# A change to a kernel

A Trainium2 kernel in raw Bass. Each change is traced through the code before it is run; then its result is given, and at the end why.

## The inputs

From the reference program:

~~~python
D_MODEL = 1024
BATCH = 1
SEQ = 256
DEPTH = 2
DEC_BATCH = 8
DEC_SEQ = 4
PAST_LEN = 1024
PAGE_SIZE = 128
C_CONV = 512
CONV_W = 31
N_HEADS = 8
N_KV = 2
HG = N_HEADS // N_KV
HEAD_DIM = 64
CMP_LEN = 32
CMP_STRIDE = 16
CMP_HID = 64
SLC_BLK = 64
N_SEL = 16
WINDOW = 512
ROPE_THETA = 10000.0
WIN_QBLK = 128
SLC_QBLK = 64
D_FF = ((-(-8 * D_MODEL // 3) + 255) // 256) * 256
ALPHA = (2.0 * DEPTH) ** 0.25
BETA = (8.0 * DEPTH) ** -0.25
LN_EPS = 1e-5
MASK_VALUE = -1e30
FORCE_SCORE = 1e4
KV_W = N_KV * HEAD_DIM
SPLIT_SIZES = (C_CONV, C_CONV, N_HEADS * HEAD_DIM, KV_W, KV_W, KV_W, KV_W, KV_W, KV_W, 3 * N_HEADS, D_MODEL, D_MODEL)
D_IN = sum(SPLIT_SIZES)
SCALE = HEAD_DIM ** -0.5
kernel_name = 'hybrid_conformer_nsa_decode_step'
~~~

The reference program's inputs, by name, type and shape:

~~~text
x_prompt: float32 [1, 256, 1024]
x_sample: float32 [8, 4, 1024]
cache_cmp_k: float32 [2, 80, 128, 2, 64]
cache_cmp_v: float32 [2, 80, 128, 2, 64]
cache_slc_k: float32 [2, 80, 128, 2, 64]
cache_slc_v: float32 [2, 80, 128, 2, 64]
state_win_k: float32 [2, 8, 512, 2, 64]
state_win_v: float32 [2, 8, 512, 2, 64]
state_conv: float32 [2, 8, 30, 512]
page_table: int32 [8, 8]
w_in: float32 [2, 1024, 4376]
cmp_pe_k: float32 [2, 32, 64]
cmp_w1_k: float32 [2, 32, 64, 64]
cmp_w2_k: float32 [2, 64, 64]
cmp_pe_v: float32 [2, 32, 64]
cmp_w1_v: float32 [2, 32, 64, 64]
cmp_w2_v: float32 [2, 64, 64]
conv_w: float32 [2, 31, 512]
conv_b: float32 [2, 512]
conv_ln_g: float32 [2, 512]
conv_ln_b: float32 [2, 512]
w_conv_out: float32 [2, 512, 1024]
w_attn_out: float32 [2, 512, 1024]
w_o: float32 [2, 1024, 1024]
ln1_g: float32 [2, 1024]
ln1_b: float32 [2, 1024]
w_gate: float32 [2, 1024, 2816]
w_up: float32 [2, 1024, 2816]
w_down: float32 [2, 2816, 1024]
ln2_g: float32 [2, 1024]
ln2_b: float32 [2, 1024]
~~~

## The kernel

This version passes the check below. Parts that the changes do not touch are left out, as marked.

~~~python
from contextlib import ExitStack
import numpy as np
import concourse.bass as bass
from concourse import mybir
F32 = mybir.dt.float32
F32R = mybir.dt.float32r
I32 = mybir.dt.int32
ALU = mybir.AluOpType
ACT = mybir.ActivationFunctionType
AX = mybir.AxisListType.X
P = 128
DEPTH, D_MODEL, SEQ, DEC_B, DEC_T = 2, 1024, 256, 8, 4
TOK = SEQ + DEC_B * DEC_T
TOKX = TOK + 2
# ... lines 15 to 26 left out
KD = D_MODEL // P
KC = C_CONV // P
KF = D_FF // P
NCMP_P = (SEQ - CMP_LEN) // STRIDE + 1
NCMP_S = (PAST + DEC_T - CMP_LEN) // STRIDE + 1
PAGES = PAST // PAGE
HALF = SEQ // P
TAIL = CONV_W - 1
CH_IN = 8 + 6 + 4 + 16
CH_MIX = KD
CH_WO = KD
# ... lines 38 to 40 left out
O_MIX = CH_IN
O_WO = O_MIX + 2 * KD
O_GU = O_WO + KD
O_DOWN = O_GU + 2 * KF
OUTS = O_DOWN + KD
SLOTS = 3
PAIRS = 3
AHEAD = SLOTS + PAIRS
EARLY = 18
FIRST_GU = CH_IN + CH_MIX + CH_WO
LEAD = EARLY + PAIRS
PG_SLOTS = 3
SMALL = {}
# ... lines 54 to 56 left out
    SMALL[_n] = slice(_at, _at + _w)
# ... lines 58 to 61 left out
for _n, _w in [("ident", P), ("turn", P), ("mean_c", P), ("group", P), ("cos", TOK), ("sin", TOK),
               ("causal", 2 * P), ("cmp_mask", HALF * 16), ("seen", HALF), ("new_mask", 2 * NEW), ("win_mask", 4),
               ("head", 8), ("spread", 2 * P), ("own_kv", 2), ("block", 14), ("masked", 14)]:
# ... lines 65 to 71 stand in the diff
def make_constants():
# ... lines 73 to 107 left out
def decoder_kernel(nc, xT, consts, page_table, weights, small, w1, w2, cmp_pages, slc_pages, win, past_u,
                   yT, kv_out, p_conv_out, s_conv_out, win_out):
    with ExitStack() as ctx:
        def tile(name, *free):
            return ctx.enter_context(nc.sbuf_tensor(name, [P] + list(free), F32))
        class Signal:
            def __init__(self, name, per_layer, unit=1, ahead=True):
                self.ahead = ahead
                self.sem, self.per_layer, self.unit, self.name = ctx.enter_context(nc.semaphore(name)), per_layer, unit, name
                self.count = 0
            def __call__(self, layer, k):
                assert (-self.per_layer if self.ahead else 0) < k <= self.per_layer, (self.name, k)
                return self.sem, layer * (self.per_layer * self.unit) + (self.per_layer * self.ahead + k) * self.unit
            def up(self, instruction):
                self.count += 1
                instruction.then_inc(self.sem, self.unit)
                return self.count
            def begin(self, eng):
                eng.sem_inc(self.sem, self.per_layer * self.unit)
            def end(self):
                assert self.count == self.per_layer, (self.name, self.count, self.per_layer)
        x_hi = ctx.enter_context(nc.sbuf_tensor("x_hi", [P, KD, TOKX], F32R))
        x_lo = ctx.enter_context(nc.sbuf_tensor("x_lo", [P, KD, TOKX], F32R))
        res = tile("res", KD * TOK)
        sq = tile("sq", KD * TOK)
# ... lines 133 to 140 left out
        resv = res[:, :].rearrange("p (k t) -> p k t", k=KD)
        sqv = sq[:, :].rearrange("p (k t) -> p k t", k=KD)
        u_p = tile("u_p", KC, TAIL + TOK)
# ... lines 144 to 149 left out
        nsa_hi = ctx.enter_context(nc.sbuf_tensor("nsa_hi", [P, KD, 24], F32R))
        nsa_lo = ctx.enter_context(nc.sbuf_tensor("nsa_lo", [P, KD, 24], F32R))
        conv_hi = nc.alloc_sbuf_tensor_at("conv_hi", [P, KC, TOK], F32R, offset=hid_at + 4 * 2 * KD * TOK)
        conv_lo = nc.alloc_sbuf_tensor_at("conv_lo", [P, KC, TOK], F32R, offset=nc.sbuf_base)
        u_s = tile("u_s", KC, DEC_B, TAIL + DEC_T)
# ... lines 155 to 160 stand in the diff
        k_raw = sq[:, 0:2 * TOK].rearrange("p (c t) -> p c t", c=2)
# ... lines 162 to 169 left out
        xc = sq[:, 576:1120].rearrange("p (a s n) -> p a s n", a=2, s=8)
# ... lines 171 to 179 left out
        rstd = sig_u[:, 1]
        sums = sig_u[:, 0]
        mean_sb = sqv[:, 1]
# ... lines 183 to 188 stand in the diff
        unit_top, unit_share, unit_total = tile("unit_top", 2, 8), tile("unit_share", 2, 8), tile("unit_total", 2, 8)
        imp = tile("imp", 2, 16)
# ... lines 191 to 196 stand in the diff
        w2_sb = tile("w2_sb", 2, 64)
        wch = tile("wch", SLOTS, 8, P)
        w_hi = ctx.enter_context(nc.sbuf_tensor("w_hi", [P, PAIRS, 8, P], F32R))
# ... lines 200 to 205 stand in the diff
        bank = [ctx.enter_context(nc.psum_tensor("proj%d" % i, [P, 512], F32)) for i in range(2)]
        ps_s = ctx.enter_context(nc.psum_tensor("ps_s", [P, 2, 512], F32))
        ps_w = ctx.enter_context(nc.psum_tensor("ps_w", [P, 512], F32))
        ps_t = ctx.enter_context(nc.psum_tensor("ps_t", [P, 2, 512], F32))
        ps_o = ctx.enter_context(nc.psum_tensor("ps_o", [P, 512], F32))
        ps_m = ps_t[:, 0, :]
# ... lines 212 to 215 left out
        seed_ps, mean_ps, square_ps = ps_o[:, 0:TOK], ps_s[:, 0, 0:TOK], ps_s[:, 1, 0:TOK]
# ... lines 217 to 228 stand in the diff
        pe_emb = [s(n).rearrange("p (c w) -> p c w", c=KD) for n in ("pek", "pev")]
# ... lines 230 to 237 left out
        kv_stored = Signal("kv_stored", 1, 16)
        conv_stored = Signal("conv_stored", 2, 16)
        win_stored = Signal("win_stored", 2, 16)
        out_done = Signal("out_done", OUTS)
# ... lines 242 to 259 left out
        out_read = [Signal("out_read%d" % i, OUTS // 2) for i in range(2)]
        ACT_ORDER, DVE_ORDER, POOL_ORDER = 256, 512, 64
        act_order = Signal("act_order", ACT_ORDER)
# ... lines 263 to 269 left out
        x_hi_ready = Signal("x_hi_ready", 3 * KD)
# ... lines 271 to 278 left out
        sd_ready = Signal("sd_ready", 3)
        swish_ready = Signal("swish_ready", 1)
        gexp1 = Signal("gexp1", 2)
        gwin_ready = Signal("gwin_ready", 2)
        gexp2 = Signal("gexp2", 2)
        gpt_act = Signal("gpt_act", 2)
        uexp = Signal("uexp", 8)
        upt_ready = Signal("upt_ready", 8)
        ax_ready = Signal("ax_ready", 4)
        x_ready = Signal("x_ready", 2 * KD)
        ffn_tanh = Signal("ffn_tanh", KF)
        dve_order = Signal("dve_order", DVE_ORDER)
# ... lines 291 to 301 left out
        normed = Signal("normed", 10)
        nsa_ready = Signal("nsa_ready", 1)
        x_lo_ready = Signal("x_lo_ready", 3 * KD)
# ... lines 305 to 314 left out
        spread_read = Signal("spread_read", 1)
        gneg1 = Signal("gneg1", 2)
        gimp = Signal("gimp", 2)
        gneg2 = Signal("gneg2", 2)
        gp_ready = Signal("gp_ready", 2)
        gpt_dve = Signal("gpt_dve", 2)
        gcopy_ready = Signal("gcopy_ready", 2)
        gm_read = Signal("gm_read", 2)
        go_ready = Signal("go_ready", 2)
        us_read = Signal("us_read", 8)
        uneg = Signal("uneg", 8)
        up_ready = Signal("up_ready", 8)
# ... lines 327 to 336 stand in the diff
        carrier_sp = ctx.enter_context(nc.semaphore("carrier_sp"))
        y_stored = ctx.enter_context(nc.semaphore("y_stored"))
# ... lines 339 to 379 left out
        block = ctx.enter_context(nc.Block())
        @block.sync
        def _(sp):
            for sig in chunk_in + [small_in, w1_in]:
                sig.begin(sp)
            def wait_alone(sem, value):
                sp.wait_ge(sem, value)
                sp.sem_inc(carrier_sp, 1)
# ... lines 388 to 419 left out
            def lead(layer, first):
                for j in range(LEAD):
                    load_chunk(layer, j)
                    if j == 0 and first:
# ... lines 424 to 431 stand in the diff
                    if j == SLOTS and first:
                        sp.wait_ge(table_in, 16)
# ... lines 434 to 474 left out
            body(DEPTH - 1, False)
# ... lines 476 to 482 stand in the diff
            sp.wait_ge(*conv_stored(DEPTH - 1, 2))
            sp.wait_ge(*win_stored(DEPTH - 1, 2))
        @block.gpsimd
        def _(pool):
# ... lines 487 to 508 left out
            lo_ready.count = 0
# ... lines 510 to 516 stand in the diff
                    return w.unsqueeze(2).unsqueeze(3).broadcast_to([P, KC, DEC_B, DEC_T])
                def do(i):
                    pool.wait_ge(*pool_order(layer, pool_order.up(i)))
# ... lines 520 to 523 left out
                        do(nc.gpsimd.tensor_tensor(out, out, tap_s[:], ALU.add))
# ... lines 525 to 530 stand in the diff
                for n in range(EARLY + PAIRS, CHUNKS):
# ... lines 532 to 541 left out
        def _(pe):
# ... lines 543 to 547 left out
            def start_out(layer, o):
# ... lines 549 to 572 stand in the diff
            def down(layer, n):
                ps = start_out(layer, O_DOWN + n)
# ... lines 575 to 620 left out
            def features_end(layer, which, step):
# ... lines 622 to 626 left out
                if step == 1:
                    pe.wait_ge(*squared(layer, 2 + 6 * which + 5))
                    mm(square_ps, k("mean_c"), sqv[:, KD - 2], start=False, stop=False)
                    pe.wait_ge(*block_shifted(layer, which, KD - 1))
                    stat_done.up(mm(mean_ps, k("mean_c"), resv[:, KD - 1], start=False, stop=True))
# ... lines 632 to 640 stand in the diff
                    pe.wait_ge(*xc_ready(layer, 1))
                    pe.wait_ge(*upt_ready(layer, 0))
# ... lines 643 to 782 left out
            def group_turn(layer, gr):
                pe.wait_ge(*gcopy_ready(layer, gr + 1))
# ... lines 785 to 795 stand in the diff
                    last = mm(dst, nsa_hi[:, kb], x_lo[:, kb, 0:TOK], start=False, stop=kb == KD - 1)
# ... lines 797 to 804 left out
                def turn(i):
                    o = (10, 12, 14, 15, 16, 17)[i]
# ... lines 807 to 812 stand in the diff
                    turned.up(mm(turn_ps[i][:, 0:TOK], k("turn"), src, start=True, stop=True))
# ... lines 814 to 900 left out
# ... lines 901 to 932 stand in the diff
                signal, count = last_use(user)
                act.wait_ge(*signal(layer, count - back * signal.per_layer))
                hi_ready.up(nc.scalar.activation(w_hi[:, n % PAIRS].rearrange("p k n -> p (k n)"),
                                                 wch[:, n % SLOTS].rearrange("p k n -> p (k n)"), ACT.Copy))
            def do(out, in_, func, sig=None, wait=True, **kw):
                i = nc.scalar.activation(out, in_, func, **kw)
                sig = sig or act_order
                n = sig.up(i)
                if wait:
                    act.wait_ge(*sig(now["layer"], n))
            def read_out(o, out, func, wait=False, **kw):
                act.wait_ge(*out_done(now["layer"], o + 1))
                i = nc.scalar.activation(out, bank[o % 2][:, 0:TOK], func, **kw)
                i.then_inc(out_read[o % 2].sem, 1)
# ... lines 947 to 1000 left out
            def features_square(layer, which, n):
                act.wait_ge(*block_shifted(layer, which, 2 * n if n < 2 else n + 2))
                if n < 2:
                    do((sqv[:, 0:2], second_squares)[n], resv[:, 2 * n:2 * n + 2], ACT.Square, squared, wait=False)
                else:
                    do((third_squares[:, 0], third_squares[:, 1], sqv[:, KD - 2], sqv[:, KD - 1])[n - 2], resv[:, n + 2], ACT.Square,
# ... lines 1007 to 1019 stand in the diff
# ... lines 1020 to 1055 left out
            def load_page(layer, i, j):
                slot = i % PG_SLOTS
                if j == 0:
                    user, back = before(i, 8, PG_SLOTS)
                    sig, count = page_user(user)
                    act.wait_ge(*sig(layer, count - back * sig.per_layer))
                    act.sem_inc(carrier_act, 1)
                page = act.value_load(table[0:1, bass.ds((i % 4) * 2 * PAGES + j, 1)], min_val=0, max_val=POOL - 1)
                act.dma_start(pg[:, slot, bass.ds(j, 1)], cmp_pages[bass.ds(layer, 1), bass.ds(page, 1)].rearrange(
                    "a b p n -> p (a b) n")).then_inc(pages_in[slot].sem, 16)
# ... lines 1066 to 1072 left out
            with layers(act) as layer:
# ... lines 1074 to 1085 left out
                def fill_out():
# ... lines 1087 to 1100 stand in the diff
                for o, dst in zip(range(8, 18), [kv[:, KCR], kv[:, VCR], k_raw[:, 0], kv[:, VSL], k_raw[:, 1], kv[:, VWI]]
# ... lines 1102 to 1140 left out
                fill_out()
# ... lines 1142 to 1148 stand in the diff
                do(sq[:, 0:KC * TOK], conv.rearrange("p k t -> p (k t)"), ACT.Tanh, swish_ready)
# ... lines 1150 to 1203 left out
                for which in range(2):
# ... lines 1205 to 1233 left out
                    else:
                        high_part(layer, FIRST_GU + PAIRS)
                        for i in range(KF):
# ... lines 1237 to 1241 left out
                            if i:
                                high_part(layer, FIRST_GU + 2 * i + PAIRS)
# ... lines 1244 to 1250 stand in the diff
                            do(hid_hi[:, i], product_ps, ACT.Copy, hid_hi_ready, wait=False)
                        do(warm[:], eps[:, 0:1], ACT.Sqrt, wait=False)
                        n = SEED
# ... lines 1254 to 1299 stand in the diff
                if wait:
                    dve.wait_ge(*sig(now["layer"], n))
            def read_out(o, i, wait=True):
                i.then_inc(out_read[o % 2].sem, 1)
                if wait:
                    dve.wait_ge(*out_read[o % 2](now["layer"], o // 2 + 1))
            def convolve(n):
                for _ in range(n):
                    c, tap = next(now["taps"])
                    so_far, in_ = tap_ps[:, c % 2], u_p[:, c, tap:tap + SEQ]
                    out = conv[:, c, 0:SEQ] if tap == CONV_W - 1 else so_far
                    if tap or c >= 2:
                        dve.wait_ge(*dve_order(now["layer"], now["tap_at"][c if tap else c - 2]))
                    if tap:
                        i = v.scalar_tensor_tensor(out=out, in0=in_, scalar=conv_w[:, c, tap:tap + 1], in1=so_far, op0=ALU.mult, op1=ALU.add)
                    else:
                        i = v.tensor_scalar(out, in_, conv_w[:, c, 0:1], s("conv_b")[:, c:c + 1], ALU.mult, ALU.add)
                    if (c, tap) == (KC - 1, CONV_W - 1):
                        do(i, conv_ready)
                    else:
                        do(i, wait=False)
                        now["tap_at"][c] = dve_order.count
# ... lines 1322 to 1368 left out
            def scale(two):
                do(v.tensor_tensor(two, two, rstd.unsqueeze(1).broadcast_to([P, 2, TOK]), ALU.mult), normed, wait=False)
# ... lines 1371 to 1375 left out
            def features_in(layer, which, low):
# ... lines 1377 to 1383 left out
                for n in range(KD):
# ... lines 1385 to 1408 left out
                    if n == 6:
                        do(v.tensor_tensor(sums, sum_ps, resv[:, 6], ALU.add), sum_ready)
# ... lines 1411 to 1417 stand in the diff
                dve.wait_ge(*stat_done(layer, 3 * which + 5))
                do(v.scalar_tensor_tensor(out=out, in0=square_ps, scalar=0.5, in1=sqv[:, 0], op0=ALU.mult, op1=ALU.subtract), var_ready)
            def center(c):
# ... lines 1421 to 1443 stand in the diff
                pr, pc = unit_probs(u)
# ... lines 1445 to 1498 left out
                do(v.scalar_tensor_tensor(out=imp[:, 0, 0:14], in0=ps_g[:, 0:14], scalar=share[:, 0:1], in1=k("block"), op0=ALU.is_equal, op1=ALU.mult))
                do(v.tensor_reduce(share[:, 1:2], imp[:, 0, 0:14], AX, ALU.max))
                do(v.scalar_tensor_tensor(out=drop[:, 1:15], in0=k("block"), scalar=share[:, 1:2], in1=k("masked"), op0=ALU.is_equal, op1=ALU.mult))
# ... lines 1502 to 1535 left out
            with layers(dve) as layer:
# ... lines 1537 to 1561 stand in the diff
                do(v.tensor_scalar(x_hi[:, :, TOK:TOK + 1], g1, -1.0, None, ALU.mult), wait=False)
                do(v.tensor_copy(x_hi[:, :, TOK + 1:TOKX], b1))
# ... lines 1564 to 1574 stand in the diff
# ... lines 1575 to 1582 left out
                    do(v.tensor_tensor(dst, src, k("cos"), ALU.mult))
# ... lines 1584 to 1681 left out
                def add_x(n):
                    blocks = slice(2 * n, 2 * n + 2)
# ... lines 1684 to 1690 stand in the diff
                    if n:
                        dve.wait_ge(*mixed_ready(layer, n))
# ... lines 1693 to 1698 left out
                low_mixed(KD - 1)
# ... lines 1700 to 1711 stand in the diff
                def unshift(o, sums_at, out):
                    dve.wait_ge(*out_done(layer, o + 1))
                    do(v.tensor_copy(sums_at, bank[o % 2][:, TOK:TOKX]))
                    read_out(o, v.scalar_tensor_tensor(out=out, in0=mean_sb, scalar=sums_at[:, 0:1], in1=bank[o % 2][:, 0:TOK],
# ... lines 1716 to 1721 stand in the diff
                    if i == 0:
                        dve.wait_ge(*sd_ready(layer, 2))
# ... lines 1724 to 1733 left out
                    dve.wait_ge(*ffn_tanh(layer, i + 1))
                    do(v.scalar_tensor_tensor(out=both, in0=tanh_ps, scalar=1.0, in1=gate_n, op0=ALU.add, op1=ALU.mult))
# ... lines 1736 to 1749 stand in the diff
# ... lines 1750 to 1819 left out
~~~

## The check

Each version is built for the chip and then run in the instruction-level simulator with its race detector on. The run must end, and the outputs must be finite and agree with the reference within bounds. A version can fail by a data race, a semaphore race, a deadlock, NaN or inf, wrong values, a read of memory that it has not written, or a refusal by the build. The simulator fills memory that was never written with NaN and refuses most reads of bytes that still belong to an earlier tile.

## Change 1, to the kernel above

~~~diff
--- before.py
+++ after.py
@@ -65,7 +65,8 @@
     CONST[_n] = slice(_at, _at + _w)
     _at += _w
 N_CONST = _at
-STEADY = {"norm": 29, "block": 2}
+RAW = 2 * KC
+ACT_PAGES = {o: 2 if o < 10 else 1 for o in range(6, EARLY)}
 def unit_of(u):
     return u // HALF, u % HALF
 C_WIN, C_NW, C_CMP, C_NS, C_SLC, C_END = 0, 512, 544, 608, 640, 1664
@@ -155,6 +156,8 @@
         sig_u = tile("sig_u", 2, TOK)
         attn_hi, attn_lo = (nc.alloc_sbuf_tensor_at("attn_" + n, [P, HG, TOK], F32R, offset=nc.sbuf_base + i * 4 * HG * TOK)
                             for i, n in enumerate(("hi", "lo")))
+        xr_hi = nc.alloc_sbuf_tensor_at("xr_hi", [P, KD, TOKX], F32R, offset=nc.sbuf_base)
+        xr_lo_a = nc.alloc_sbuf_tensor_at("xr_lo_a", [P, 5, TOKX], F32R, offset=nc.sbuf_base + 4 * KD * TOKX)
         q_raw = tile("q_raw", HG, TOK)
         q_rot = tile("q_rot", HG, TOK)
         group_rows = sq[:, 13 * P:14 * P]
@@ -183,6 +186,7 @@
         shifted_g, normed_g, gate_n, both = q_raw[:, 0], q_raw[:, 1], q_raw[:, 2], q_raw[:, 3]
         shifted_u = q_rot[:, 0]
         sd = sqv[:, 2]
+        rstd_sb = sqv[:, 4]
         sums_of = tile("sums_of", 3, 2)
         alpha_gb = tile("alpha_gb", 2 * KD)
         top = tile("top", 8)
@@ -191,6 +195,7 @@
         drop = tile("drop", 16)
         eps = tile("eps", 1)
         warm = tile("warm", 1)
+        gb2 = tile("gb2", 2 * KD)
         cst = tile("cst", N_CONST)
         vp_cmp = cst[:, CONST["spread"]][:, 0:P]
         sm = tile("sm", N_SMALL)
@@ -200,6 +205,7 @@
         w_lo = ctx.enter_context(nc.sbuf_tensor("w_lo", [P, PAIRS, 8, P], F32R))
         tap_s = res[:, KD * TOK - KC * NEW:].rearrange("p (c b t) -> p c b t", c=KC, b=DEC_B)
         hid_lo = nc.alloc_sbuf_tensor_at("hid_lo", [P, KF, TOK], F32R, offset=nc.sbuf_base + 4 * 2 * PAGES * 2 * P)
+        xr_lo_b = nc.alloc_sbuf_tensor_at("xr_lo_b", [P, 3, TOKX], F32R, offset=nc.sbuf_base + 4 * (2 * PAGES * 2 * P + KF * TOK))
         pg = tile("pg", PG_SLOTS, 2 * PAGES, 2 * P)
         wn = tile("wn", 4, 2 * WINDOW)
         table = ctx.enter_context(nc.sbuf_tensor("table", [1, DEC_B * PAGES], I32))
@@ -217,12 +223,15 @@
         sum_ps = ps_w[:, 0:TOK]
         mixed_ps = [ps_s[:, 0, 0:TOK], ps_s[:, 1, 0:TOK], ps_t[:, 0, 0:TOK], ps_t[:, 1, 0:TOK]]
         second_squares, third_squares = ps_t[:, :, 0:TOK], ps_s[:, :, 0:TOK]
+        fixed_ps, gate_ps = ps_t[:, 0, 0:TOK], ps_t[:, 1, 0:TOK]
         rstd_ps, tanh_ps, up_ps, product_ps = ps_w[:, 0:TOK], ps_o[:, 0:TOK], ps_g[:, 0:TOK], ps_s[:, 1, 0:TOK]
         SEED = KD // 2
         def k(name):
             return cst[:, CONST[name]]
         def s(name):
             return sm[:, SMALL[name]]
+        def xr_lo(c):
+            return xr_lo_a[:, c] if c < 5 else xr_lo_b[:, c - 5]
         conv_w = s("conv_w").rearrange("p (c w) -> p c w", c=KC)
         nsa = s("nsa").rearrange("p (c w) -> p c w", c=KD)
         w1_sb = gate_b.rearrange("p k t -> p (k t)")[:, 0:2 * KD * P].rearrange("p (a c w) -> p a c w", a=2, c=KD)
@@ -327,10 +336,19 @@
         uo_ready = Signal("uo_ready", 8)
         mixed_ready = Signal("mixed_ready", KD)
         half_centered = Signal("half_centered", 2)
+        raw_hi_ready = Signal("raw_hi_ready", KD)
+        raw_lo_ready = Signal("raw_lo_ready", KD)
+        sm_free = Signal("sm_free", 1)
+        rstd_ready = Signal("rstd_ready", 1)
+        rstd_copied = Signal("rstd_copied", 1)
+        gate_fixed = Signal("gate_fixed", KC)
+        gate_tanh = Signal("gate_tanh", KC)
+        u_taken = Signal("u_taken", KC)
         x_in = [ctx.enter_context(nc.semaphore(f"x_in{half}")) for half in range(2)]
         first_hi = ctx.enter_context(nc.semaphore("first_hi"))
         const_in = ctx.enter_context(nc.semaphore("const_in"))
         table_in = ctx.enter_context(nc.semaphore("table_in"))
+        mean_zero = ctx.enter_context(nc.semaphore("mean_zero"))
         zeroed = ctx.enter_context(nc.semaphore("zeroed"))
         carrier_pe = ctx.enter_context(nc.semaphore("carrier_pe"))
         carrier_act = ctx.enter_context(nc.semaphore("carrier_act"))
@@ -424,8 +442,8 @@
                         for half in range(2):
                             blocks = slice(half * KD // 2, (half + 1) * KD // 2)
                             sp.dma_start(resv[:, blocks], xT[:, blocks]).then_inc(x_in[half], 16)
-                    if j == (SLOTS - 1 if first else SLOTS + 1):
-                        wait_alone(*x_ready(layer, 0))
+                    if j == (SLOTS - 1 if first else 0):
+                        wait_alone(*sm_free(layer, 0))
                         small_in.up(sp.dma_start(sm[:], small[bass.ds(layer, 1)].rearrange("a p n -> p (a n)")))
                         if first:
                             load_past(layer)
@@ -476,7 +494,7 @@
             for j in range(PAIRS):
                 load_chunk(DEPTH, j, DEPTH - 1)
             for c in range(0, KD, 2):
-                sp.wait_ge(*x_ready(DEPTH - 1, KD + c + 2))
+                sp.wait_ge(*x_ready(DEPTH, c + 2))
                 sp.dma_start(yT[:, c:c + 2], resv[:, c:c + 2]).then_inc(y_stored, 16)
             sp.wait_ge(y_stored, 16 * KD // 2)
             sp.wait_ge(*kv_stored(DEPTH - 1, 1))
@@ -510,7 +528,8 @@
             with layers(pool) as layer:
                 for n in range(PAIRS, EARLY + PAIRS):
                     low_part(layer, n)
-                pool.wait_ge(*out_read[1](layer, KC))
+                pool.wait_ge(*u_taken(layer, KC))
+                pool.wait_ge(*x_lo_ready(layer, KD))
                 pool.wait_ge(*small_in(layer, 1))
                 out = conv[:, :, SEQ:TOK].rearrange("p c (b t) -> p c b t", b=DEC_B)
                 def tap_weight(w):
@@ -525,6 +544,7 @@
                 conv_s_ready.up(nc.gpsimd.tensor_tensor(out, out, tap_weight(s("conv_b")), ALU.add))
                 def center_half():
                     pool.wait_ge(*mean_copied(layer, 2))
+                    pool.wait_ge(*raw_lo_ready(layer, KD))
                     for c in range(SEED, KD, 2):
                         two = resv[:, c:c + 2]
                         half_centered.up(nc.gpsimd.tensor_tensor(two, two, mean_sb.unsqueeze(1).broadcast_to([P, 2, TOK]), ALU.subtract))
@@ -549,24 +569,24 @@
                 assert o == state["out"]
                 state["out"] += 1
                 pe.wait_ge(*out_read[o % 2](layer, o // 2))
-                return bank[o % 2][:, 0:TOKX if O_GU <= o < O_DOWN else TOK]
+                return bank[o % 2][:, 0:TOKX if O_GU <= o < O_DOWN or o < RAW else TOK]
             def project_x(layer, o, j, first):
                 x = (mix_hi, mix_lo) if O_WO <= o < O_GU else (x_hi, x_lo)
-                n = TOKX if O_GU <= o < O_DOWN else TOK
+                n = TOKX if O_GU <= o < O_DOWN or o < RAW else TOK
                 ps = start_out(layer, o)
                 pe.wait_ge(*lo_ready(layer, j + 1))
                 hi, lo = w_hi[:, j % PAIRS], w_lo[:, j % PAIRS]
                 for kb in range(KD):
+                    if o == 0:
+                        pe.wait_ge(*raw_lo_ready(layer, kb + 1 - KD))
                     if first is not None:
                         pe.wait_ge(*x_lo_ready(layer, first + kb + 1))
+                    x_h, x_l = (xr_hi[:, kb], xr_lo(kb)) if o < RAW else (x[0][:, kb], x[1][:, kb])
                     if o in (EARLY - 2, EARLY - 1):
                         compress_rows(layer, o - (EARLY - 2), kb)
-                    mm(ps, hi[:, kb], x[0][:, kb, 0:n], start=kb == 0, stop=False)
-                    mm(ps, lo[:, kb], x[0][:, kb, 0:n], start=False, stop=False)
-                    last = mm(ps, hi[:, kb], x[1][:, kb, 0:n], start=False, stop=kb == KD - 1)
-                    if first == -KD and kb < KD - 1:
-                        for _ in range(STEADY["block"]):
-                            mm(ps_m[:, 0:TOK], hi[:, kb], x_hi[:, kb, 0:TOK], start=True, stop=True)
+                    mm(ps, hi[:, kb], x_h[:, 0:n], start=kb == 0, stop=False)
+                    mm(ps, lo[:, kb], x_h[:, 0:n], start=False, stop=False)
+                    last = mm(ps, hi[:, kb], x_l[:, 0:n], start=False, stop=kb == KD - 1)
                     if o == O_GU:
                         features_end(layer, 0, kb)
                 out_done.up(last)
@@ -632,9 +652,6 @@
                 if step == 2:
                     pe.wait_ge(*squared(layer, 2 + 6 * which + 6))
                     stat_done.up(mm(square_ps, k("mean_c"), sqv[:, KD - 1], start=False, stop=True))
-            def keep_busy(n):
-                for _ in range(n):
-                    mm(ps_m[:, 0:P], k("mean_c"), k("cos")[:, 0:P], start=True, stop=True)
             def compress_rows(layer, c, sp_):
                 if c == 0 and sp_ == 0:
                     pe.wait_ge(*w1_in(layer, 2))
@@ -785,11 +802,12 @@
                 gout_turned.up(pe.transpose(ps_o[:, P:2 * P], group_rows, k("ident")))
             with layers(pe) as layer:
                 state["out"] = 0
-                for o in range(8):
-                    project_x(layer, o, o, -KD if o == 0 else None)
+                for o in range(RAW):
+                    project_x(layer, o, o, None)
                 pe.wait_ge(*nsa_ready(layer, 1))
                 pe.wait_ge(*uo_ready(layer, 0))
                 for kb in range(KD):
+                    pe.wait_ge(*x_lo_ready(layer, kb + 1))
                     dst = ps_o[0:24, 0:TOK]
                     mm(dst, nsa_hi[:, kb], x_hi[:, kb, 0:TOK], start=kb == 0, stop=False)
                     mm(dst, nsa_lo[:, kb], x_hi[:, kb, 0:TOK], start=False, stop=False)
@@ -807,6 +825,7 @@
                     pe.wait_ge(*out_read[o % 2](layer, o // 2 + 1))
                     if i == 0:
                         pe.wait_ge(*gates_read(layer, 1))
+                        pe.wait_ge(*u_taken(layer, KC))
                     if i >= 2:
                         pe.wait_ge(*roped(layer, i - 1))
                     src = k_raw[:, i] if i < 2 else q_raw[:, i - 2]
@@ -901,32 +920,31 @@
                 for n in range(KD):
                     branch_out(layer, KD + n)
                 for n in range(KD):
-                    project_x(layer, O_WO + n, CH_IN + CH_MIX + n, 0 if n == 0 else None)
+                    project_x(layer, O_WO + n, CH_IN + CH_MIX + n, KD if n == 0 else None)
                     if n == SEED:
                         features_seed(layer, 0)
                 for n in range(2 * KF):
-                    project_x(layer, O_GU + n, FIRST_GU + n, KD if n == 0 else None)
+                    project_x(layer, O_GU + n, FIRST_GU + n, 2 * KD if n == 0 else None)
                 for n in range(KD):
                     down(layer, n)
                     if n == SEED:
                         features_seed(layer, 1)
                 for step in range(3):
                     features_end(layer, 1, step)
-                keep_busy(STEADY["norm"])
             for sig in (out_done, down_used, gates_turned, gout_turned, gates_done, turned, v_turned, h_done, w2_done, stat_done, spread_done, gm_done, gs_done,
                         gsum_done, gt_done, gpv_done, us_done, ut_done, upv_done):
                 sig.end()
         @block.scalar
         def _(act):
             owned = (act_order, conv_hi_ready, attn_hi_ready, hid_hi_ready, gates_act, hi_ready, x_hi_ready, gates_read, xc_ready, v_ready, h1_ready, hsq_ready, hth_ready, cmp_ready, squared, mean_squared, mean_copied, sd_ready,
-                     swish_ready, gexp1, gwin_ready, gexp2, gpt_act, uexp, upt_ready, ax_ready, x_ready, ffn_tanh)
+                     swish_ready, gexp1, gwin_ready, gexp2, gpt_act, uexp, upt_ready, ax_ready, x_ready, ffn_tanh, raw_hi_ready, rstd_copied, gate_tanh)
             for sig in owned + (out_read[0], out_read[1], kv_stored, conv_stored, win_stored):
                 sig.begin(act)
             act.dma_start(table[:], page_table).then_inc(table_in, 16)
             now = {}
             def first_high(c):
                 act.wait_ge(x_in[c // (KD // 2)], 16)
-                nc.scalar.activation(x_hi[:, c, 0:TOK], resv[:, c], ACT.Copy).then_inc(first_hi, 1)
+                nc.scalar.activation(xr_hi[:, c, 0:TOK], resv[:, c], ACT.Copy).then_inc(first_hi, 1)
             def high_part(layer, n):
                 user, back = before(n, CHUNKS, PAIRS)
                 act.wait_ge(*chunk_in[n % SLOTS](layer, n // SLOTS + 1))
@@ -1007,13 +1025,22 @@
                        squared, wait=False)
             def features_high(layer, c):
                 do(x_hi[:, c, 0:TOK], resv[:, c], ACT.Copy, x_hi_ready, wait=False, scale=s("g1")[:, c:c + 1])
+            def features_raw(layer, c):
+                do(xr_hi[:, c, 0:TOK], resv[:, c], ACT.Copy, raw_hi_ready, wait=False, scale=gb2[:, c:c + 1])
+            def affine(layer, pair):
+                act.wait_ge(*normed(layer, pair + 1))
+                for c in (2 * pair, 2 * pair + 1):
+                    do(resv[:, c], resv[:, c], ACT.Identity, x_ready, wait=False, scale=gb2[:, c:c + 1], bias=gb2[:, KD + c:KD + c + 1])
+            def features_rounded(layer, pair):
+                for c in (2 * pair, 2 * pair + 1):
+                    act.wait_ge(*x_ready(layer, c + 1))
+                    do(x_hi[:, c, 0:TOK], resv[:, c], ACT.Copy, x_hi_ready, wait=False)
             def features_root(layer, which):
                 act.wait_ge(*stat_done(layer, 3 * which + 4))
                 do(sqv[:, 0], mean_ps, ACT.Square, mean_squared, wait=False, scale=0.5)
                 do(mean_sb, mean_ps, ACT.Copy, mean_copied, wait=False, scale=0.5)
                 act.wait_ge(*var_ready(layer, which + 1))
-                deviation = rstd if which else sd
-                do(deviation, deviation, ACT.Sqrt, sd_ready, bias=eps[:, 0:1])
+                do(sd, sd, ACT.Sqrt, sd_ready, bias=eps[:, 0:1])
             def unit_act(layer, u, part):
                 n = P * (unit_of(u)[1] + 1)
                 pr, pc = unit_probs(u)
@@ -1087,14 +1114,37 @@
                     fill_high(fill_read())
                 def chunk_read(o):
                     high_part(layer, o + PAIRS)
-                    if EARLY - 2 * PAGES <= o:
-                        load_page(layer, 2, o - (EARLY - 2 * PAGES))
-                for n in range(KC):
+                    for j in range(ACT_PAGES.get(o, 0)):
+                        load_page(layer, 2, j + sum(ACT_PAGES[p] for p in ACT_PAGES if p < o))
+                def gate(n):
+                    act.wait_ge(*gate_fixed(layer, n + 1))
                     if n >= 2:
-                        act.wait_ge(*out_read[1](layer, n - 1))
-                    read_out(2 * n, sig_u[:, n % 2], ACT.Tanh, scale=0.5)
-                    chunk_read(2 * n)
-                    chunk_read(2 * n + 1)
+                        act.wait_ge(*u_taken(layer, n - 1))
+                    do(sig_u[:, n % 2], gate_ps, ACT.Tanh, gate_tanh, wait=False, scale=0.5, bias=sums_of[:, 2, n % 2:n % 2 + 1])
+                act.wait_ge(*rstd_ready(layer, 0))
+                do(rstd_sb, rstd_ps, ACT.Copy, rstd_copied, wait=False)
+                act.wait_ge(*out_done(layer, 1))
+                chunk_read(0)
+                affine(layer, 0)
+                gate(0)
+                features_rounded(layer, 0)
+                act.wait_ge(*out_done(layer, 2))
+                chunk_read(1)
+                affine(layer, 1)
+                features_rounded(layer, 1)
+                chunk_read(2)
+                affine(layer, 2)
+                gate(1)
+                features_rounded(layer, 2)
+                chunk_read(3)
+                affine(layer, 3)
+                features_rounded(layer, 3)
+                chunk_read(4)
+                gate(2)
+                chunk_read(5)
+                chunk_read(6)
+                gate(3)
+                chunk_read(7)
                 act.wait_ge(*gates_done(layer, 1))
                 do(gates_f[0:24], ps_o[0:24, 0:TOK], ACT.Tanh, gates_act, scale=0.5)
                 act.wait_ge(*kv_stored(layer, 0))
@@ -1142,7 +1192,7 @@
                 conv_root(layer)
                 do(warm[:], eps[:, 0:1], ACT.Exp, wait=False)
                 group_act(layer, 0, 0)
-                act.wait_ge(*normed(layer, 2))
+                act.wait_ge(*normed(layer, 6))
                 for c in range(KC):
                     do(conv[:, c], conv[:, c], ACT.Identity, scale=half_gb[:, c:c + 1], bias=half_gb[:, KC + c:KC + c + 1], wait=c == KC - 1)
                 fill_out()
@@ -1244,7 +1294,7 @@
                             high_part(layer, FIRST_GU + 2 * i + PAIRS + 1)
                             if 2 <= i < 2 + KD:
                                 c = i - 2
-                                act.wait_ge(*normed(layer, 3 + c // 2))
+                                act.wait_ge(*normed(layer, 7 + c // 2))
                                 do(resv[:, c], resv[:, c], ACT.Identity, x_ready, scale=alpha_gb[:, c:c + 1],
                                    bias=alpha_gb[:, KD + c:KD + c + 1], wait=False)
                             act.wait_ge(*hid_ready(layer, i + 1))
@@ -1254,46 +1304,55 @@
                         for c in range(CH_DOWN - 1):
                             if n < KD - 1 and 8 * c + 7 >= KF * (n + 1) + 8:
                                 if n == SEED:
-                                    features_square(layer, 1, 0)
-                                    features_square(layer, 1, 1)
+                                    act.wait_ge(*sm_free(layer, 1))
+                                    act.wait_ge(*kv_stored(layer, 1))
+                                    for pair in range(2):
+                                        features_square(layer, 1, pair)
+                                        features_raw(layer, 2 * pair)
+                                        features_raw(layer, 2 * pair + 1)
                                 features_square(layer, 1, n - 2)
+                                features_raw(layer, n)
                                 n += 1
                             j = CHUNKS - CH_DOWN + PAIRS + c
                             high_part(*((layer, j) if j < CHUNKS else (layer + 1, j - CHUNKS)))
                         assert n == KD - 1
                         features_square(layer, 1, n - 2)
+                        features_raw(layer, n)
                         features_root(layer, 1)
                         high_part(layer + 1, 2)
-                        gn, bn = s("g2"), s("b2")
-                        for c in range(KD):
-                            if c % 2 == 0:
-                                act.wait_ge(*normed(layer, 7 + c // 2))
-                            do(resv[:, c], resv[:, c], ACT.Identity, x_ready, scale=gn[:, c:c + 1], bias=bn[:, c:c + 1], wait=False)
-                            if c:
-                                act.wait_ge(*x_ready(layer, KD + c))
-                                do(x_hi[:, c - 1, 0:TOK], resv[:, c - 1], ACT.Copy, x_hi_ready, wait=False)
-                        act.wait_ge(*x_ready(layer, 2 * KD))
-                        do(x_hi[:, KD - 1, 0:TOK], resv[:, KD - 1], ACT.Copy, x_hi_ready, wait=True)
                         do(warm[:], eps[:, 0:1], ACT.Tanh, wait=False)
                 act.sem_inc(act_order.sem, ACT_ORDER - act_order.count)
                 act_order.count = ACT_ORDER
             for sig in owned:
                 sig.end()
+            now["layer"] = DEPTH
+            act_order.count = x_ready.count = 0
+            for pair in range(KD // 2):
+                affine(DEPTH, pair)
         @block.vector
         def _(dve):
             v = nc.vector
             owned = (dve_order, conv_lo_ready, attn_lo_ready, hid_lo_ready, nsa_ready, x_lo_ready, x_sum, conv_ready, roped, qs_ready, hs_ready, hin_ready, hg_ready, centered, shifted, var_ready, sum_ready, square_sum_ready, normed, conv_act, gate_normed, hid_ready,
-                     spread_read, gneg1, gm_read, gimp, gneg2, gp_ready, gpt_dve, gcopy_ready, go_ready, us_read, uneg, up_ready, uo_ready, mixed_ready)
+                     spread_read, gneg1, gm_read, gimp, gneg2, gp_ready, gpt_dve, gcopy_ready, go_ready, us_read, uneg, up_ready, uo_ready, mixed_ready, raw_lo_ready, sm_free, rstd_ready, gate_fixed, u_taken)
             for sig in owned:
-                if sig is not x_lo_ready:
+                if sig not in (raw_lo_ready, rstd_ready):
                     sig.begin(dve)
-            dve.sem_inc(x_lo_ready.sem, 2 * KD)
+            now = {"layer": 0}
+            v.memset(mean_ps, 0.0)
+            v.memset(rstd_ps, 1.0).then_inc(rstd_ready.sem, 1)
+            v.memset(gb2[:, 0:KD], 1.0)
+            v.memset(gb2[:, KD:2 * KD], 0.0)
+            v.memset(mean_sb, 0.0).then_inc(mean_zero, 1)
+            dve.wait_ge(mean_zero, 1)
+            zero = mean_sb[:, 0:2 * KD].rearrange("p (k n) -> p k n", n=2)
+            v.tensor_copy(xr_hi[:, :, TOK:TOKX], zero)
+            v.tensor_copy(xr_lo_a[:, :, TOK:TOKX], zero[:, 0:5])
+            v.tensor_copy(xr_lo_b[:, :, TOK:TOKX], zero[:, 5:KD])
             for c in range(KD):
                 dve.wait_ge(x_in[c // (KD // 2)], 16)
                 dve.wait_ge(first_hi, c + 1)
-                v.tensor_tensor(x_lo[:, c, 0:TOK], resv[:, c], x_hi[:, c, 0:TOK].bitcast(F32), ALU.subtract).then_inc(x_lo_ready.sem, 1)
+                v.tensor_tensor(xr_lo(c)[:, 0:TOK], resv[:, c], xr_hi[:, c, 0:TOK].bitcast(F32), ALU.subtract).then_inc(raw_lo_ready.sem, 1)
             dve.wait_ge(zeroed, 1)
-            now = {}
             def do(i, sig=None, wait=True):
                 sig = sig or dve_order
                 n = sig.up(i)
@@ -1411,7 +1470,10 @@
                         squares_in(third_squares, 4)
                         do(v.tensor_tensor(sqv[:, 0], sqv[:, 0], sqv[:, 1], ALU.add), square_sum_ready)
                         low(3)
-                for c in range(4, KD):
+                        if which:
+                            low(4)
+                            low(5)
+                for c in range(6 if which else 4, KD):
                     low(c)
             def take_variance(layer, which, out):
                 dve.wait_ge(*mean_copied(layer, which + 1))
@@ -1421,23 +1483,15 @@
                 two = resv[:, c:c + 2]
                 do(v.scalar_tensor_tensor(out=two, in0=mean_ps.unsqueeze(1).broadcast_to([P, 2, TOK]), scalar=-0.5, in1=two,
                                           op0=ALU.mult, op1=ALU.add))
-            def features_norm(layer, low):
-                take_variance(layer, 1, rstd)
-                center(0)
-                dve.wait_ge(*sd_ready(layer, 3))
-                do(v.reciprocal(rstd, rstd))
-                scale(resv[:, 0:2])
-                center(2)
-                scale(resv[:, 2:4])
-                low(0)
-                low(1)
-                dve.wait_ge(*half_centered(layer, 1))
-                scale(resv[:, 4:6])
-                low(2)
-                dve.wait_ge(*half_centered(layer, 2))
-                scale(resv[:, 6:8])
-                for c in range(3, KD):
-                    low(c)
+            def norm_pair(layer, pair, copied=True):
+                two = resv[:, 2 * pair:2 * pair + 2]
+                if pair < 2:
+                    center(2 * pair)
+                else:
+                    dve.wait_ge(*half_centered(layer, pair - 3))
+                if pair == 0 and copied:
+                    dve.wait_ge(*rstd_copied(layer, 1))
+                do(v.tensor_tensor(two, two, rstd_ps.unsqueeze(1).broadcast_to([P, 2, TOK]), ALU.mult), normed, wait=False)
             def unit_first(layer, u):
                 t = unit_of(u)[1]
                 n = P * (t + 1)
@@ -1537,25 +1591,55 @@
                 now["layer"] = layer
                 dve.wait_ge(*past_in(layer, 1))
                 dve.wait_ge(*conv_stored(layer, 0))
+                def unshift_raw(o, sums_at):
+                    dve.wait_ge(*out_done(layer, o + 1))
+                    do(v.tensor_copy(sums_at, bank[o % 2][:, TOK:TOKX]))
+                    read_out(o, v.scalar_tensor_tensor(out=fixed_ps, in0=mean_sb, scalar=sums_at[:, 0:1], in1=bank[o % 2][:, 0:TOK],
+                                                       op0=ALU.mult, op1=ALU.add))
+                def fix_gate(c):
+                    unshift_raw(2 * c, sums_of[:, 0])
+                    do(v.tensor_scalar(sums_of[:, 2, c % 2:c % 2 + 1], sums_of[:, 0, 1:2], 0.5, None, ALU.mult), wait=False)
+                    do(v.tensor_tensor(gate_ps, fixed_ps, rstd_sb, ALU.mult), gate_fixed)
                 def take_u(c):
-                    dve.wait_ge(*out_read[0](layer, c + 1))
+                    unshift_raw(2 * c + 1, sums_of[:, 1])
+                    do(v.tensor_tensor(fixed_ps, fixed_ps, rstd_sb, ALU.mult))
+                    dve.wait_ge(*gate_tanh(layer, c + 1))
                     su = sig_u[:, c % 2]
                     do(v.tensor_scalar(su, su, 0.5, 0.5, ALU.mult, ALU.add))
-                    o = 2 * c + 1
-                    dve.wait_ge(*out_done(layer, o + 1))
-                    do(v.tensor_tensor(u_p[:, c, TAIL:TAIL + SEQ], bank[1][:, 0:SEQ], su[:, 0:SEQ], ALU.mult), wait=False)
-                    read_out(o, v.tensor_tensor(u_s[:, c, :, TAIL:], bank[1][:, SEQ:TOK].rearrange("p (b t) -> p b t", b=DEC_B),
-                                                su[:, SEQ:TOK].rearrange("p (b t) -> p b t", b=DEC_B), ALU.mult))
+                    bias = sums_of[:, 1, 1:2]
+                    do(v.scalar_tensor_tensor(out=u_p[:, c, TAIL:TAIL + SEQ], in0=fixed_ps[:, 0:SEQ], scalar=bias, in1=su[:, 0:SEQ],
+                                              op0=ALU.add, op1=ALU.mult), wait=False)
+                    do(v.scalar_tensor_tensor(out=u_s[:, c, :, TAIL:], in0=fixed_ps[:, SEQ:TOK].rearrange("p (b t) -> p b t", b=DEC_B),
+                                              scalar=bias, in1=su[:, SEQ:TOK].rearrange("p (b t) -> p b t", b=DEC_B),
+                                              op0=ALU.add, op1=ALU.mult), u_taken)
+                def low_features(c):
+                    dve.wait_ge(*x_hi_ready(layer, c + 1))
+                    do(v.tensor_tensor(x_lo[:, c, 0:TOK], resv[:, c], x_hi[:, c, 0:TOK].bitcast(F32), ALU.subtract), x_lo_ready, wait=False)
                 now["taps"] = iter([(c, tap) for c0 in (0, 2) for tap in range(CONV_W) for c in (c0, c0 + 1)])
                 now["tap_at"] = {}
+                dve.wait_ge(*raw_lo_ready(layer, 0))
+                norm_pair(layer, 0)
+                fix_gate(0)
+                norm_pair(layer, 1)
                 take_u(0)
+                norm_pair(layer, 2)
+                fix_gate(1)
+                norm_pair(layer, 3)
                 take_u(1)
+                for c in range(4):
+                    low_features(c)
+                fix_gate(2)
+                for c in range(4, KD):
+                    low_features(c)
+                take_u(2)
                 dve.wait_ge(*small_in(layer, 1))
                 for c in range(2):
                     do(v.tensor_copy(xc[:, c, :, 32:34], pe_emb[c]), wait=False)
                 nsa_f = s("nsa").rearrange("p (c w) -> p c w", c=KD)
                 do(v.tensor_copy(nsa_hi[:], nsa_f))
                 do(v.tensor_tensor(nsa_lo[:], nsa_f, nsa_hi[:].bitcast(F32), ALU.subtract), nsa_ready)
+                fix_gate(3)
+                take_u(3)
                 do(v.tensor_scalar(half_gb[:], sm[:, SMALL["cg"].start:SMALL["cb"].stop], 0.5, None, ALU.mult))
                 do(v.tensor_scalar(alpha_gb[:], sm[:, SMALL["g1"].start:SMALL["b1"].stop], ALPHA, None, ALU.mult))
                 g1, b1 = s("g1").unsqueeze(2), s("b1").unsqueeze(2)
@@ -1564,11 +1648,7 @@
                 do(v.scalar_tensor_tensor(out=x_lo[:, :, TOK:TOK + 1], in0=g1, scalar=-1.0, in1=x_hi[:, :, TOK:TOK + 1].bitcast(F32),
                                           op0=ALU.mult, op1=ALU.subtract), wait=False)
                 do(v.tensor_tensor(x_lo[:, :, TOK + 1:TOKX], b1, x_hi[:, :, TOK + 1:TOKX].bitcast(F32), ALU.subtract), wait=False)
-                convolve(8)
-                take_u(2)
-                convolve(10)
-                take_u(3)
-                convolve(26)
+                convolve(44)
                 dve.wait_ge(const_in, 16)
                 dve.wait_ge(*gates_read(layer, 1))
                 do(v.tensor_scalar(gates[:], gates[:], 0.5, 0.5, ALU.mult, ALU.add))
@@ -1684,7 +1764,7 @@
                     do(v.tensor_tensor(resv[:, blocks], x_hi[:, blocks, 0:TOK].bitcast(F32), x_lo[:, blocks, 0:TOK].bitcast(F32), ALU.add),
                        x_sum, wait=False)
                 def low_mixed(c):
-                    dve.wait_ge(*x_hi_ready(layer, c + 1))
+                    dve.wait_ge(*x_hi_ready(layer, KD + c + 1))
                     do(v.tensor_tensor(mix_lo[:, c], mixed_ps[c % 4], mix_hi[:, c].bitcast(F32), ALU.subtract), x_lo_ready, wait=False)
                 for n in range(KD):
                     o = O_MIX + KD + n
@@ -1700,12 +1780,23 @@
                 for n in range(4):
                     add_x(n)
                 def low_shifted(c):
-                    dve.wait_ge(*x_hi_ready(layer, KD + c + 1))
+                    dve.wait_ge(*x_hi_ready(layer, 2 * KD + c + 1))
                     do(v.scalar_tensor_tensor(out=x_lo[:, c, 0:TOK], in0=resv[:, c], scalar=s("g1")[:, c:c + 1],
                                               in1=x_hi[:, c, 0:TOK].bitcast(F32), op0=ALU.mult, op1=ALU.subtract), x_lo_ready, wait=False)
-                def low_features(c):
-                    dve.wait_ge(*x_hi_ready(layer, 2 * KD + c + 1))
-                    do(v.tensor_tensor(x_lo[:, c, 0:TOK], resv[:, c], x_hi[:, c, 0:TOK].bitcast(F32), ALU.subtract), x_lo_ready, wait=False)
+                def low_raw(c):
+                    dve.wait_ge(*raw_hi_ready(layer, c + 1))
+                    do(v.scalar_tensor_tensor(out=xr_lo(c)[:, 0:TOK], in0=resv[:, c], scalar=gb2[:, c:c + 1],
+                                              in1=xr_hi[:, c, 0:TOK].bitcast(F32), op0=ALU.mult, op1=ALU.subtract), raw_lo_ready, wait=False)
+                def raw_columns():
+                    dve.wait_ge(*kv_stored(layer, 1))
+                    g2, b2 = gb2[:, 0:KD].unsqueeze(2), gb2[:, KD:2 * KD].unsqueeze(2)
+                    do(v.tensor_scalar(xr_hi[:, :, TOK:TOK + 1], g2, -1.0, None, ALU.mult), wait=False)
+                    do(v.tensor_copy(xr_hi[:, :, TOK + 1:TOKX], b2))
+                    for lo, blocks in ((xr_lo_a, slice(0, 5)), (xr_lo_b, slice(5, KD))):
+                        do(v.scalar_tensor_tensor(out=lo[:, :, TOK:TOK + 1], in0=g2[:, blocks], scalar=-1.0,
+                                                  in1=xr_hi[:, blocks, TOK:TOK + 1].bitcast(F32), op0=ALU.mult, op1=ALU.subtract), wait=False)
+                        do(v.tensor_tensor(lo[:, :, TOK + 1:TOKX], b2[:, blocks], xr_hi[:, blocks, TOK + 1:TOKX].bitcast(F32), ALU.subtract),
+                           wait=False)
                 def low_hidden(i):
                     dve.wait_ge(*hid_hi_ready(layer, i + 1))
                     do(v.tensor_tensor(hid_lo[:, i], product_ps, hid_hi[:, i].bitcast(F32), ALU.subtract), hid_lo_ready)
@@ -1716,6 +1807,7 @@
                                                        op0=ALU.mult, op1=ALU.add))
                 features_in(layer, 0, low_shifted)
                 take_variance(layer, 0, sd)
+                do(v.tensor_copy(gb2[:], sm[:, SMALL["g2"].start:SMALL["b2"].stop]), sm_free)
                 for i in range(KF):
                     o = O_GU + 2 * i
                     unshift(o, sums_of[:, i % 2], shifted_g)
@@ -1736,14 +1828,20 @@
                     do(v.scalar_tensor_tensor(out=product_ps, in0=up_ps, scalar=sums_of[:, 2, 1:2], in1=both, op0=ALU.add, op1=ALU.mult),
                        hid_ready)
                 low_hidden(KF - 1)
-                dve.wait_ge(*x_ready(layer, KD))
-                features_in(layer, 1, lambda c: None)
-                features_norm(layer, low_features)
-                dve.wait_ge(*x_lo_ready(layer, 3 * KD))
+                raw_columns()
+                dve.wait_ge(*x_ready(layer, 2 * KD))
+                features_in(layer, 1, low_raw)
+                take_variance(layer, 1, sd)
+                dve.wait_ge(*sd_ready(layer, 3))
+                do(v.reciprocal(rstd_ps, sd), rstd_ready)
                 dve.sem_inc(dve_order.sem, DVE_ORDER - dve_order.count)
                 dve_order.count = DVE_ORDER
             for sig in owned:
                 sig.end()
+            now["layer"] = DEPTH
+            dve_order.count = normed.count = 0
+            for pair in range(KD // 2):
+                norm_pair(DEPTH, pair, copied=False)
 def _arrange(a):
     g = {n: np.asarray(v) for n, v in a.items()}
     x = np.concatenate([g["x_prompt"].reshape(SEQ, D_MODEL), g["x_sample"].reshape(NEW, D_MODEL)])
~~~

### Trace

1. Hunks in order.
 - `STEADY` goes; `RAW = 2*KC` = 8 and `ACT_PAGES` arrive.
 - `xr_hi` and `xr_lo_a` alias `nc.sbuf_base` ahead of `q_raw`; `xr_lo_b` aliases `pg`.
 - `rstd_sb = sqv[:, 4]`, `gb2`, and `fixed_ps`/`gate_ps` (the `ps_t` banks) are new. Eight Signals and `mean_zero` are new.
 - SP loads `sm` on `sm_free`; the final store waits `x_ready(DEPTH, ...)`.
 - Pool waits `u_taken`, `x_lo_ready`, `raw_lo_ready`.
 - PE projects o < 8 from raw features with 290 columns; filler matmuls go.
 - ACT gains `gate`, `affine`, `features_rounded`, `features_raw`, plus a tail at layer DEPTH.
 - DVE gains an initialization, `norm_pair`, `unshift_raw`, `low_raw`, `raw_columns`, and a tail.

2. Signal arithmetic. `raw_lo_ready` has 8 per layer and skips `begin`, so PE's `raw_lo_ready(layer, kb + 1 - KD)` is 8·layer + kb + 1. Startup supplies 1..8; layer 0's `low_raw` supplies 9..16, which layer 1 reads. Pool's `raw_lo_ready(layer, KD)` is 16 in layer 0, the end of that layer's `low_raw`. `rstd_ready(layer, 0)` is layer + 1: the memset gives 1, layer 0's reciprocal gives 2. `half_centered(layer, pair - 3)` asks 1 and 2 in layer 0, covered by the initial 2, then 3 and 4, given by layer 0's `center_half`. At DEPTH it asks 5 and 6, and k = -1 passes the assertion -2 < k.

3. Totals asserted by `end`. `normed` has 4 pairs, 2 for the convolution, 4 for the first norm: 10, and the waits moved to 6 and `7 + c // 2`. `x_ready` has 8 from `affine` and 8 from the alpha step: 16. `x_hi_ready` and `x_lo_ready` are now ordered features, mixed, shifted, and waits moved to KD and 2·KD in `low_mixed`, `low_shifted` and `project_x`. `gate_fixed`, `gate_tanh` and `u_taken` get 4 each. These totals agree.

4. Does layer 0 compute the plain input? `mean_ps` and `mean_sb` are 0, `rstd_ps` is 1, `gb2` is 1 and 0, and the two extra columns of every xr block are copied from zeros after `dve.wait_ge(mean_zero, 1)`. `norm_pair` and `affine` are identities. `first_high` fills `xr_hi[:, c, 0:TOK]` and DVE fills all 8 `xr_lo` blocks. Nothing PE reads is unwritten.

5. Algebra in layer 1. `raw_columns` gives -g2 and b2 with low parts from `gb2`. The bank holds W·(g·x), `sums_at[0]` is -W·g and `sums_at[1]` is W·b. `mean_sb * sums + bank`, times `rstd_sb`, plus W·b is the projection of the normalized x. The tanh takes scale 0.5 with half the bias, from `sums_of[:, 2, c % 2]`, written before `gate_fixed` rises. Widths are 290 of 512. Each DVE operation here has one PSUM tensor input (`mean_sb` with bank, `fixed_ps` with `rstd_sb`, `fixed_ps` with `su`), which the Trainium skill's PSUM page requires. The values agree.

6. Startup turns of the three engines. ACT copies rstd, waits `out_done` 1, `chunk_read(0)`, `affine(0)` (normed 1), `gate(0)` (gate_fixed 1). DVE gives `norm_pair(0)`, `fix_gate(0)`, `norm_pair(1)`, `take_u(0)`, which needs `out_done` 2 and `gate_tanh` 1. PE's o = 2 needs the first even read, given by `fix_gate(0)`. Middle: `gate(1)` needs `gate_fixed` 2 after `out_done` 3; `norm_pair(3)` follows and serves `affine(3)`; `take_u(1)` needs only tanh 2; `low_features(0..3)` then find the rounded blocks. Last: `gate(3)` needs `fix_gate(3)` and `out_done` 7, whose chunk 6 came at `chunk_read(3)`; `take_u(3)` needs `out_done` 8, chunk 7 from `chunk_read(4)`. No engine waits on a later self.

7. PSUM banks. May ACT and DVE meet in `ps_w`? `rstd_copied(layer, 1)` precedes DVE's first read of `rstd_ps`, so reads do not overlap. `gate_ps` is rewritten by `fix_gate(c+1)` only after `take_u(c)` waited for the tanh; before `fix_gate(2)` it is `take_u(1)`. `fixed_ps` is DVE's alone until `turn(0)`, where PE waits `u_taken(layer, KC)`. The later `mean_ps` readers finish before `take_u(1)`, and PE uses beyond the eight projections follow it through bank reads.

8. `mean_sb` is also `k_raw[:, 1]`. ACT writes that after o = 12; PE's o = 9 required the read of o = 7 from `read_out`, which is DVE's last use of `mean_sb`. `rstd_sb` lies at 1152..1439, past `xc` which ends at 1120. Other tenants of `sq` stand in left-out lines.

9. `xr_lo_b` inside `pg`. Its offset is 4096 + 22·288 = 10432 floats, length 870, ending at 11302 of 12288. Slot 2 begins at 8192, so it occupies page columns 2240..3109, pages 8 to 12. `load_page(layer, 2, ...)` begins at `chunk_read(6)`, possibly while o = 7 still reads. `ACT_PAGES` puts j = 0..7 at o = 6..9, and j = 8 at o = 10, after the reuse wait of chunk 10's pair. By then PE has finished o = 7. The sum of pages is 16. This overlap is kept apart by the schedule of j, not by a wait at 6.

10. `xr_hi` and `xr_lo_a` cover 9280 + 5800 = 15080 bytes, over `q_raw`, `q_rot` (9216) and what follows; `kv` is likely there, but the declaration is left out. Writers wait `kv_stored(layer, 1)` in ACT and in `raw_columns`. FFN readers of `q_raw` end before `low_hidden(KF - 1)`; ACT's `features_raw` sits behind `block_shifted`, later still. The next overwrite, `kv[:, KCR]`, follows o = 8, hence all raw reads. Whether `win_stored` reads `kv` is not shown.

11. Does `low(4)`, `low(5)` at n == 6 lock DVE against ACT? `squares_in(third_squares, 4)` beside it already needs the squares of blocks 4 and 5, and ACT issues `features_raw(layer, n)` directly after each square. `features_raw(5)` comes at c = 17, whose preceding `high_part` needs only down output 6 started. That proceeds.

12. `sm` reload. In layer 0 the last DVE readers of g1, g2, b2 precede `sm_free`; ACT's `features_high` is before `low_shifted`. `gb2` is rewritten after all `affine` uses, and `features_raw` waits `sm_free(layer, 1)`. Clean.

13. Pool's `tap_s` lies in the tail of `resv` block 7: `x_lo_ready(layer, KD)` puts it after the last read of x, rebuilt later by `add_x`. `center_half` waits for both raw parts before altering `resv`. Convolution counts: 8 + 10 + 26 = 44, kept.

14. Left-out risk: the store of `u_p`/`u_s` may wait on `out_read[1](layer, KC)`, which now rises before `u_taken`. Those lines are not shown. `DVE_ORDER` 512 also gains some tens of increments; the total cannot be formed.

15. Weighing: no printed line gives a fault. The riskiest new access is `xr_lo_b` under the page loads, closed by `ACT_PAGES` placing page 8 at o = 10. The forecast is a pass, with the unseen store wait and the DVE order count as the residue.

Verdict before the run: it passes the check (chance of passing: 72 in 100).

### Result

The version passed the check. It also gave the right result on a Trainium2 chip.

## Why change 1 passed

A near version failed with a data race:

~~~text
RaceCondition: Single-core race (core 0)
READ(sq) without proper synchronization with prior op WRITE(sq) which is DVE instruction #73, but this READ is only synchronized with DVE instructions through #72.
Prior Instruction I-11718 : DVE TensorCopy wait:S[u_taken]>=R[DVE_tmp_11694] out=[dt.float32@sq_set+608:[[2304, 128], [34, 8], [1, 2]]] in=[dt.float32@sm_set+360:[[392, 128], [1, 16]]]  update:S[dve_order]++1
[cut]
~~~

From that version to this one:

~~~diff
--- before.py
+++ after.py
@@ -349,4 +349,5 @@
         const_in = ctx.enter_context(nc.semaphore("const_in"))
         table_in = ctx.enter_context(nc.semaphore("table_in"))
+        mean_zero = ctx.enter_context(nc.semaphore("mean_zero"))
         zeroed = ctx.enter_context(nc.semaphore("zeroed"))
         carrier_pe = ctx.enter_context(nc.semaphore("carrier_pe"))
@@ -544,4 +545,5 @@
                 def center_half():
                     pool.wait_ge(*mean_copied(layer, 2))
+                    pool.wait_ge(*raw_lo_ready(layer, KD))
                     for c in range(SEED, KD, 2):
                         two = resv[:, c:c + 2]
@@ -1341,5 +1343,6 @@
             v.memset(gb2[:, 0:KD], 1.0)
             v.memset(gb2[:, KD:2 * KD], 0.0)
-            dve.wait_ge(*dve_order(0, dve_order.up(v.memset(mean_sb, 0.0))))
+            v.memset(mean_sb, 0.0).then_inc(mean_zero, 1)
+            dve.wait_ge(mean_zero, 1)
             zero = mean_sb[:, 0:2 * KD].rearrange("p (k n) -> p k n", n=2)
             v.tensor_copy(xr_hi[:, :, TOK:TOKX], zero)
@@ -1631,4 +1634,6 @@
                 take_u(2)
                 dve.wait_ge(*small_in(layer, 1))
+                for c in range(2):
+                    do(v.tensor_copy(xc[:, c, :, 32:34], pe_emb[c]), wait=False)
                 nsa_f = s("nsa").rearrange("p (c w) -> p c w", c=KD)
                 do(v.tensor_copy(nsa_hi[:], nsa_f))
@@ -1636,6 +1641,4 @@
                 fix_gate(3)
                 take_u(3)
-                for c in range(2):
-                    do(v.tensor_copy(xc[:, c, :, 32:34], pe_emb[c]), wait=False)
                 do(v.tensor_scalar(half_gb[:], sm[:, SMALL["cg"].start:SMALL["cb"].stop], 0.5, None, ALU.mult))
                 do(v.tensor_scalar(alpha_gb[:], sm[:, SMALL["g1"].start:SMALL["b1"].stop], ALPHA, None, ALU.mult))
~~~

The place that broke in the near version is `xc`, whose two extra columns DVE fills with `do(v.tensor_copy(xc[:, c, :, 32:34], pe_emb[c]), wait=False)`. No semaphore of its own announces them to readers. Here the copies stand before the `nsa_hi` copy. After that copy DVE waits for its `dve_order` count, which includes them, and the next operation raises `nsa_ready`. PE waits `nsa_ready(layer, 1)` ahead of outputs 16 and 17, where `compress_rows` runs. `u_taken(layer, KC)` comes later still and covers them too.

The near version put the same loop after `take_u(3)`, behind both signals. The diff also gives the `mean_sb` memset its own semaphore and makes `center_half` wait for `raw_lo_ready`; the message concerns neither. Its message names that copy: output at `sq` + 608, which is 576 + 32, with `S[u_taken]` in its wait. The read is ordered only through DVE #72 and the copy is #73. The reader is not named; likely a PE read of `xc` in `compress_rows`, whose lines are left out.

Before the change the loop already stood ahead of `nsa_ready`. The change puts `fix_gate(3)` and `take_u(3)` after it. The deciding rule comes from the message and the code: a read is ordered after another engine's write only if its engine's waits cover that write.

The trace in hindsight. The forecast was right, but no step examined the pe_emb copies; step 8 only bounded `xc` at 1120. Steps 2 to 7 and 9 carried the pass.

Step 6 is false in "`take_u(1)` needs only tanh 2": `unshift_raw(3, ...)` first waits `out_done` 4. The turn still proceeds, since chunk 3 comes from `chunk_read(0)`.

The other figures recount: pages 8 to 12, page 8 at o = 10, 15080 bytes, c = 17, 44 taps.

Steps 8, 10 and 14 rested partly on left-out lines. The pass settles, for the checker, the other `sq` tenants, the `kv` store, the `u_p`/`u_s` store and the `DVE_ORDER` limit; the chip run showed a right result.

To carry over. When a change reorders work around a signal that also covers writes without a signal of their own (`wait=False` copies into a shared scratch buffer), check that each such write still precedes the increment its readers wait for.
